# A change to a kernel

A Trainium2 kernel in raw Bass for eight cores. Each change is traced through the code before it is run; then its result is given, and at the end why.

## The inputs

From the reference program:

~~~python
D_MODEL = 2048
BATCH = 4
SEQ = 4096
DEPTH = 1
PLE_DIM = 256
D_FF = 4 * D_MODEL
EPS = 1e-6
GLA_HEADS = 4
GLA_KEY_W = D_MODEL // 4
GLA_VAL_W = D_MODEL // 2
GLA_DK = GLA_KEY_W // GLA_HEADS
GLA_DV = GLA_VAL_W // GLA_HEADS
GATE_RANK = 16
GATE_TAU = 16.0
CHUNK = 64
SB_W = D_MODEL // 2
SB_DH = 128
SB_HEADS = SB_W // SB_DH
SB_BLOCK = 128
IN_SPLITS = (GLA_KEY_W, GLA_KEY_W, GLA_VAL_W, GATE_RANK, GLA_VAL_W,
             SB_W, SB_W, SB_W, D_MODEL, D_MODEL)
IN_W = sum(IN_SPLITS)
kernel_name = "hybrid_gla_stickbreaking_gated_block"
def setup_inputs(seed: int = 0) -> dict:
    key = jax.random.key(seed)
    ks = jax.random.split(key, 20)
    def w(k, shape, fan_in):
        return jax.random.normal(k, shape, jnp.float32) * (fan_in ** -0.5)
    def gain(k, n):
        return 1.0 + 0.02 * jax.random.normal(k, (DEPTH, n), jnp.float32)
    return {
        "x": jax.random.normal(ks[0], (BATCH, SEQ, D_MODEL), jnp.float32),
        "p": jax.random.normal(ks[1], (DEPTH, BATCH, SEQ, PLE_DIM), jnp.float32),
        "norm_mix_pre": gain(ks[2], D_MODEL),
        "norm_mix_post": gain(ks[3], D_MODEL),
        "w_in": w(ks[4], (DEPTH, D_MODEL, IN_W), D_MODEL),
        "w_gate_up": w(ks[5], (DEPTH, GATE_RANK, GLA_KEY_W), GATE_RANK),
        "b_gate": 0.1 * jax.random.normal(ks[6], (DEPTH, GLA_KEY_W), jnp.float32),
        "gla_norm": gain(ks[7], GLA_DV),
        "w_branch_gla": w(ks[8], (DEPTH, GLA_VAL_W, D_MODEL), GLA_VAL_W),
        "w_branch_sb": w(ks[9], (DEPTH, SB_W, D_MODEL), SB_W),
        "w_out": w(ks[10], (DEPTH, D_MODEL, D_MODEL), D_MODEL),
        "norm_mlp_pre": gain(ks[11], D_MODEL),
        "norm_mlp_post": gain(ks[12], D_MODEL),
        "w_mlp_up": w(ks[13], (DEPTH, D_MODEL, D_FF), D_MODEL),
        "w_mlp_down": w(ks[14], (DEPTH, D_FF, D_MODEL), D_FF),
        "norm_ple": gain(ks[15], D_MODEL),
        "w_ple_gate": w(ks[16], (DEPTH, D_MODEL, D_MODEL), D_MODEL),
        "w_ple_proj": w(ks[17], (DEPTH, PLE_DIM, D_MODEL), PLE_DIM),
    }
~~~

## The kernel

This version passes the check below. Parts that the changes do not touch are left out, as marked.

~~~python
import numpy as np
import concourse.bass as bass
import concourse.mybir as mybir
from concourse.bass_utils import run_bass_kernel_spmd
from contextlib import ExitStack
F32 = mybir.dt.float32
BF16 = mybir.dt.bfloat16
AF = mybir.ActivationFunctionType
ALU = mybir.AluOpType
EPS = 1e-6
SCALE = float(128 ** -0.5)
NSLOT = 5
NA = 24
G_PRE, G_POST, G_MPRE, G_MPOST, G_PLE, G_GLA = 0, 16, 32, 48, 64, 80
class Counts:
    def __init__(self, nc, es, known):
        self.nc, self.es, self.known = nc, es, known
        self.sem, self.value, self.event = {}, {}, {}
    def get(self, name):
        if name not in self.sem:
            self.sem[name] = self.es.enter_context(self.nc.semaphore(name))
            self.value[name] = 0
        return self.sem[name]
    def sig(self, name, *keys):
        s = self.get(name)
        self.value[name] += 1
        for k in keys:
            self.event[k] = (name, self.value[name])
        return s, 1
    def dma(self, name, *keys):
        s = self.get(name)
        self.value[name] += 16
        for k in keys:
            self.event[k] = (name, self.value[name])
        return s, 16
    def at(self, *key):
        if self.known is None:
            return None
        return self.known[key]
class Queue:
    def __init__(self, eng, counts):
        self.eng, self.counts, self.had = eng, counts, {}
    def wait_ge(self, event):
        if event is not None:
            name, value = event
            if self.had.get(name, 0) < value:
                self.had[name] = value
                self.eng.wait_ge(self.counts.get(name), value)
class Plan:
    def __init__(self):
        self.items = []
        self.bank, self.before, self.in_bank = {}, {}, {}
        self.panels, self.panel_no, self.panel_end = [], {}, {}
        self.banks, self.turn = (0, 1, 2), 0
        self.late, self.att, self.aux = [], [], []
        self.att_rate = self.att_due = self.aux_rate = self.aux_due = 0.0
    def take(self, tile, bank=None):
        if bank is None:
            bank = self.banks[self.turn % len(self.banks)]
            self.turn += 1
        self.bank[tile] = bank
        self.before[tile] = self.in_bank.get(bank)
        self.in_bank[bank] = tile
    def use_panel(self, key, tile):
        if key not in self.panel_no:
            self.panel_no[key] = len(self.panels)
            self.panels.append(key)
        self.panel_end[self.panel_no[key]] = tile
    def put_att(self):
        for it in self.att.pop(0):
            if it[0] == "z":
                self.take(("z", it[1], it[2]), 3 + it[2] % 2)
            elif it[0] == "av" and it[8]:
                self.take(("head", it[1], it[3]), 5 + it[3] % 2)
            self.items.append(it)
    def some_att(self, n):
        for _ in range(min(n, len(self.att))):
            self.put_att()
    def put_aux(self):
        self.items.append(self.aux.pop(0))
    def step(self):
        for e in self.late:
            e[0] -= 1
        due = [e[1] for e in self.late if e[0] <= 0]
        self.late = [e for e in self.late if e[0] > 0]
        self.items += due
        self.att_due = self.att_due + self.att_rate if self.att else 0.0
        while self.att and self.att_due >= 1:
            self.att_due -= 1
            self.put_att()
        self.aux_due = self.aux_due + self.aux_rate if self.aux else 0.0
        while self.aux and self.aux_due >= 1:
            self.aux_due -= 1
            self.put_aux()
    def flush(self):
        while self.late:
            self.items.append(self.late.pop(0)[1])
    def tile(self, tile, atoms, keys, late=0):
        self.take(tile)
        for n, k in enumerate(keys):
            self.use_panel(k, tile + ("half",) if len(keys) == 2 and n == 0 else tile)
        for a in range(atoms):
            self.items.append(("mm", tile, a, a == atoms - 1))
            if late and a == atoms - 1:
                self.late.append([late - 1, ("plus", tile)])
                self.late.append([late, ("late", tile)])
            self.step()
    def small(self, tile, bank=None):
        self.take(tile, bank)
        self.items.append(tile)
    def attend(self, J):
        steps, n_kv = [], 0
        for h in range(8):
            for Jk in range(J, -1, -1):
                for hb in (1, 0):
                    for m in (3, 2, 1, 0):
                        m8 = 4 * hb + m
                        diag = Jk == J
                        steps.append((h, n_kv, m, 128 * (m8 // 2) if diag else 0, diag and m % 2 == 1, diag and m8 == 7, Jk == 0 and m8 == 0))
                    n_kv += 1
        out = [[("z", J, 0) + steps[0]]]
        for i, s in enumerate(steps):
            out.append([("c", J, i) + s] + ([("z", J, i + 1) + steps[i + 1]] if i + 1 < len(steps) else []))
            out.append([("av", J, i) + s])
        return out
    def prep(self, T):
        return [("x", T, c) for c in range(16)]
    def sums(self, T):
        self.small(("x_sum", T))
        self.small(("x_col", T))
    def assign_slots(self):
        free = [(i, None) for i in range(NSLOT)]
        self.slot, self.slot_before, self.load_at = [], [], {}
# ... lines 134 to 136 left out
        def load(where):
            while free and len(self.slot) < len(self.panels):
                s, n = free.pop(0)
                self.load_at.setdefault(where, []).append(len(self.slot))
                self.slot.append(s)
                self.slot_before.append(n)
        load(-1)
        for where, it in enumerate(self.items):
# ... lines 145 to 158 left out
def halves(J):
    return [(h, Jk, hb) for h in range(8) for Jk in range(J, -1, -1) for hb in (1, 0)]
def make_plan():
    P = Plan()
    put = P.items.append
# ... lines 164 to 170 left out
        for c, it in enumerate(P.prep(0)):
# ... lines 172 to 177 left out
    def proj(J, t):
        own = t == 1
        first = (J, t) == (0, 0)
        if first:
            first_tile()
        else:
            P.sums(2 * J + t)
            P.tile(("glr", J, t), 4, [])
        if J >= 2 and not own:
            for h in range(8):
                P.tile(("sk", J, t, h), 4, [("sk", h // 2, J, t)])
        for half in range(2):
            for blk in range(4):
                if half or not first:
                    P.tile(("gv", J, t, half, blk), 4, [("gv", 2 * half, J, t), ("gv", 2 * half + 1, J, t)])
            if half == 0:
                for blk in range(4):
                    P.small(("gl", J, t, blk))
        if own:
            for c in range(8):
                P.tile(("go", J, t, c), 4, [("go", c // 2, J, t)], late=2)
        for g in range(2):
            for h in (2 * g, 2 * g + 1):
                P.small(("bt", J, t, h))
            for h in (2 * g, 2 * g + 1):
                P.tile(("gk", J, t, h), 4, [("gk", g, J, t)])
            if own:
                for h in (2 * g, 2 * g + 1):
                    P.tile(("gq", J, t, h), 4, [("gq", g, J, t)])
        for blk in range(4):
            P.small(("ktr", J, t, blk))
        gla = []
        if own:
            for b in range(4):
                gla += [[("kv", J, 2 * b)], [("sc", J, 2 * b + 1)], [("o", J, 2 * b + 1)], [("ss", J, 2 * b + 1), ("kv", J, 2 * b + 1)], [], []]
        def gla_step():
            for it in gla.pop(0) if gla else []:
                if it[0] in ("sc", "ss"):
                    P.take(it, 3)
                else:
                    for b2 in range(2):
                        P.take(it + (b2,), (4 if it[0] == "kv" else 6) + b2)
                put(it)
        for h in range(8):
            if J < 2 or own:
                P.tile(("sk", J, t, h), 4, [("sk", h // 2, J, t)])
                gla_step()
        for half in range(2):
            for blk in range(4):
                P.tile(("sv", J, t, half, blk), 4, [("sv", 2 * half, J, t), ("sv", 2 * half + 1, J, t)])
                gla_step()
        if own:
            for h in range(8):
                P.tile(("sq", J, t, h), 4, [("sq", h // 2, J, t)])
                gla_step()
            put(("gla_end", J))
    def norm_tiles(J, w, tile):
        def stats(b):
            put(("nr", J, w, b))
            put(("nf", J, w, b))
        def turn(b):
            for half in range(2):
                P.small(("nt", J, w, b, half))
        for b in range(4):
            tile(b)
            if b >= 2:
                turn(b - 2)
            stats(b)
        P.some_att(4)
        turn(2)
        P.some_att(4)
        turn(3)
    def norm_rest(J, w, n):
        if n < 4:
            put(("nq", J, w, n))
    def dense(J):
        put(("load_r", J))
        put(("load_g", J, 0, 0))
        put(("load_g", J, 0, 1))
        for fp in range(8):
            for nm in ("ga", "gb"):
                for c in (2 * fp, 2 * fp + 1):
                    P.tile((nm, J, c), 4, [(nm, fp, J, 0)], late=2)
            for nm in ("ya", "yb"):
                for c in (2 * fp, 2 * fp + 1):
                    P.tile((nm, J, c), 2, [("br", fp, J, 0)])
        put(("load_x", J))
        for fc in range(4):
            def out_tile(b):
                if b == 1 and 0 < fc < 3:
                    put(("load_g", J, 0, fc + 1))
                P.tile(("out", J, fc, b), 4, [("out", 2 * fc, J, 0), ("out", 2 * fc + 1, J, 0)])
# ... lines 270 to 274 left out
        for q in range(4):
# ... lines 276 to 278 left out
            for i in range(16):
                P.tile(("up", J, q, i), 4, [("up", 8 * q + i // 2, J, 0)])
# ... lines 281 to 285 left out
            for fc in range(4):
                def dn_tile(b):
# ... lines 288 to 290 left out
                    P.tile(("dn", J, q, fc, b), 4, [("dn", 8 * q + 2 * fc, J, 0), ("dn", 8 * q + 2 * fc + 1, J, 0)])
# ... lines 292 to 307 left out
            P.aux, P.aux_rate = P.prep(2 * J + 4), 0.27
        before = None
        for fc in range(4):
            for b in range(4):
                norm_rest(J, 1, 4 * fc + b)
                P.tile(("pg", J, fc, b), 4, [("pg", 2 * fc, J, 0), ("pg", 2 * fc + 1, J, 0)], late=2)
                if before:
# ... lines 315 to 321 left out
            P.put_aux()
    for J in range(4):
        if J != 1:
            P.aux, P.aux_rate = P.prep(2 * J + 1), 0.15
            proj(J, 0)
        else:
            P.aux, P.aux_rate = P.prep(3), 0.15
            P.att, P.att_rate, P.att_due = P.attend(0), 1.25, 0.0
            proj(1, 0)
            while P.att:
                P.put_att()
# ... lines 333 to 340 left out
            continue
        P.banks = (0, 1, 2, 7)
        P.att = P.attend(J)
        P.att_rate, P.att_due = len(P.att) / 800.0, 0.0
        put(("att_begin", J))
        dense(J - 1)
        while P.att:
            P.put_att()
        P.banks = (0, 1, 2)
    P.banks = (0, 1, 2, 7)
# ... lines 351 to 353 left out
def program(nc, es, counts):
    sig, at = counts.sig, counts.at
    plan = make_plan()
    def dram(name, shape, dt=F32, kind="ExternalInput"):
        return nc.dram_tensor(name, shape, dt, kind=kind).ap()
    xs = dram("xs", [8, 128, 8192])
# ... lines 360 to 377 left out
    def sb(name, shape, dt):
        return es.enter_context(nc.sbuf_tensor(name, shape, dt))
    ring = [sb("ring%d" % i, [128, 4096], BF16) for i in range(NSLOT)]
    xst = [sb("xst%d" % i, [128, 512], F32) for i in range(4)]
    rb = [sb("rb%d" % i, [128, 512], F32) for i in range(2)]
    acc = sb("acc", [128, 512], F32)
    sqt = sb("sqt", [128, 512], F32)
    H = sb("H", [128, 2048], F32)
# ... lines 386 to 391 left out
    gains = sb("gains_sb", [128, 96], F32)
# ... lines 393 to 404 left out
    def carve(a, kb, shape, dt):
        nbytes = int(np.prod(shape[1:])) * (4 if dt == F32 else 2)
        lo = int(kb * 1024)
        v = area[a][0:shape[0], lo // 2: (lo + nbytes) // 2]
        if dt == F32:
            v = v.bitcast(F32)
        if len(shape) == 3:
            v = v.rearrange("p (a b) -> p a b", a=shape[1])
        elif len(shape) == 4:
            v = v.rearrange("p (a b c) -> p a b c", a=shape[1], b=shape[2])
        return v
    S = ("S0", "S1")
# ... lines 417 to 420 left out
    gst = [[carve(s, 24 + 2 * i, [128, 512], F32) for i in range(4)] for s in S]
# ... lines 422 to 429 left out
    gv = [carve("B", 8 * t, [128, 4, 1024], BF16) for t in range(2)]
# ... lines 431 to 444 left out
    silu_g = carve("W", 0, [128, 8, 512], BF16)
# ... lines 446 to 452 left out
    Ab = [carve("W", 8 + i, [128, 512], BF16) for i in range(2)]
    Kt = [carve("W", 10 + 2 * i, [128, 2, 256], BF16) for i in range(3)]
    Vt = [carve("W", 11 + 2 * i, [128, 2, 2, 128], BF16) for i in range(3)]
    rbg = carve("B", 16, [128, 512], F32)
    ps = [es.enter_context(nc.psum_tensor("ps%d" % i, [128, 512], F32)) for i in range(8)]
    def bank(tile):
        return ps[plan.bank[tile]]
    def on_act(tile):
        return tile[-1] % 2 == 0
    def hs_of(J, wh, b):
        return hs1[b % 2] if wh == 0 else hs2[J % 2][b]
    def res_of(J, wh, b):
        return (xb if wh == 0 else h1b)[J % 2][b]
    def r_col(T, blk):
        return st[:, 80 + 4 * (T % 2) + blk:81 + 4 * (T % 2) + blk]
    def ff(fc):
        return slice(512 * fc, 512 * fc + 512)
    def u_of(J, t):
        return (uO if t else uN)[J % 2]
    def panel(key):
        return ring[plan.slot[plan.panel_no[key]]]
    def dma_wait_panel(key):
        return at("panel", plan.panel_no[key])
    def psum_free(tile):
        return at("free", plan.before[tile]) if plan.before[tile] is not None else None
    def rb_read(T):
        J, t = T // 2, T % 2
        ev = [at("free", ("sk", J, t, h)) for h in range(8)] + [at("free", ("sv", J, t, 1, blk)) for blk in range(4)]
        if t:
            ev += [at("r_out", J)] + [at("free", ("sq", J, t, h)) for h in range(8)]
        return ev
    def tensor_program():
        pe = Queue(nc.tensor, counts)
        mm = nc.tensor.matmul
        for it in plan.items:
            kind = it[0]
            if kind == "mm":
# ... lines 490 to 495 left out
                if stage in ("gv", "sv"):
                    t, half, blk = tile[2:]
                    U = u_of(J, t)
# ... lines 499 to 503 left out
                elif stage == "glr":
                    t = tile[2]
                    U = u_of(J, t)
# ... lines 507 to 510 left out
                elif stage in ("ya", "yb"):
                    c = tile[2]
                    n = 8
                    O = oaT[J % 2] if stage == "ya" else qob[J % 2]
# ... lines 515 to 539 left out
                else:
                    c = tile[-1]
                    if stage in ("gk", "gq", "go", "sk", "sq"):
                        R = u_of(J, tile[2])
                        key = (stage, c // 2, J, tile[2])
                        pe.wait_ge(at("u", 2 * J + tile[2], 4 * a + 3))
                    elif stage in ("ga", "gb"):
                        R = uO[J % 2]
                        key = (stage, c // 2, J, 0)
                    else:
                        R = u2
# ... lines 551 to 565 left out
            elif kind == "x_mm":
# ... lines 567 to 570 left out
                for tl in tiles:
                    if tl[0] == "glr":
                        inst = mm(bank(tl)[0:16, :], wglr[:, c * 16:(c + 1) * 16], uN[0][:, c, :], start=c == 0, stop=c == 15)
                    else:
                        blk = tl[4]
                        pe.wait_ge(dma_wait_panel(key))
                        inst = mm(bank(tl)[:], uN[0][:, c, blk * 128:(blk + 1) * 128], panel(key)[:, (c % 8) * 512:(c % 8 + 1) * 512], start=c == 0, stop=c == 15)
                if c == 15:
                    inst.then_inc(*sig("pe_tile", *[("tile", tl) for tl in tiles]))
            elif kind == "x_sum":
                T = it[1]
# ... lines 582 to 585 left out
            elif kind == "x_col":
                T = it[1]
# ... lines 588 to 702 left out
    def scalar_program():
        ac = Queue(nc.scalar, counts)
        act = nc.scalar.activation
        ac.wait_ge(at("gains"))
        squares = []
        def squares_free(*keys):
            for k in squares:
                ac.wait_ge(at(*k))
            squares[:] = keys
        for it in plan.items:
            kind = it[0]
            if kind == "x":
                T, c = it[1:]
                src = xst[c % 4][:]
                ac.wait_ge(at("x_in", T, c))
                if c == 0:
                    ac.wait_ge(at("tile", ("x_col", T - 1)) if T else None)
                    act(out=acc[:], in_=src, func=AF.Square).then_inc(*sig("act_x", ("x_sqd", T, c)))
                else:
                    squares_free(("x_acc", T, c))
                    act(out=sqt[:], in_=src, func=AF.Square).then_inc(*sig("act_x", ("x_sqd", T, c)))
            elif kind == "x_sum":
                T = it[1]
# ... lines 726 to 732 left out
            elif kind == "x_col":
                T = it[1]
# ... lines 735 to 737 left out
                ac.wait_ge(at("c_ln", T))
                act(out=rc, in_=rc, func=AF.Exp, scale=-0.5).then_inc(*sig("act_x", ("x_rc", T)))
            elif kind == "held" and it[1][0] == "gv":
                gv_out(ac, it[1])
            elif kind == "mm" and it[3]:
# ... lines 743 to 747 left out
                elif stage == "go":
                    c = tile[3]
                    ac.wait_ge(at("go_z", J, c))
                    act(out=o[:], in_=gst[J % 2][c % 4], func=AF.Exp, scale=-1.0).then_inc(*sig("act_out", ("sig_e", tile)))
                elif stage == "sv" and on_act(tile):
                    t, half, blk = tile[2:]
                    ac.wait_ge(at("tile", tile))
                    ac.wait_ge(at("qd", J, t, 3) if t else at("ki", J, t, 3))
                    ac.wait_ge(at("x_rc", 2 * J + t))
                    act(out=vst[:, half, blk, :], in_=o[:], func=AF.Copy, scale=r_col(2 * J + t, blk)).then_inc(*sig("act_out", ("free", tile)))
                elif stage in ("ga", "gb"):
                    c = tile[2]
                    i = 4 * (c // 2 % 2) + 2 * (stage == "gb") + c % 2
                    ac.wait_ge(at("free", tile))
                    act(out=sg[i], in_=sg[i], func=AF.Exp, scale=-1.0).then_inc(*sig("act_out", ("sig_e", tile)))
                elif stage == "out":
                    fc, b = tile[2:]
# ... lines 765 to 780 left out
                        act(out=mB[b][:, ff(fc)], in_=o[:], func=AF.Copy, scale=st[:, 36 + b:37 + b]).then_inc(*sig("act_out", ("free", tile)))
                    if q == 3:
                        ac.wait_ge(at("free", tile))
# ... lines 784 to 793 left out
                    act(out=pt[J % 2][n % 4], in_=o[:], func=AF.Exp, scale=st[:, 36 + b:37 + b]).then_inc(*sig("act_out", ("free", tile), ("sig_e", tile)))
# ... lines 795 to 812 left out
            elif kind == "nq":
# ... lines 814 to 816 left out
                for fc in range(4):
                    squares_free(("h_sq_c", J, wh, b, fc))
                    act(out=junk[:], in_=mB[b][:, ff(fc)], func=AF.Square, scale=2048 ** -0.5, accum_out=st[:, 16 + 4 * b + fc:17 + 4 * b + fc]).then_inc(
                        *sig("act_norm", ("h_sq_c", J, wh, b, fc), *([("h_sq", J, wh, b)] if fc == 3 else [])))
                ac.wait_ge(at("h_sq", J, wh, b))
# ... lines 822 to 824 left out
                ac.wait_ge(at("hms_ln", J, wh, b))
                act(out=st[:, 48 + b:49 + b] if wh else st[:, 36 + b:37 + b], in_=st[:, 44 + b:45 + b], func=AF.Exp, scale=-0.5 if wh else -1.0).then_inc(*sig("act_norm", ("hr", J, wh, b) if wh else ("r2", J, wh, b)))
            elif kind == "late":
                tile = it[1]
                stage, J = tile[:2]
                if stage == "go":
                    t_ = bank(tile)[:]
                elif stage == "pg":
                    t_ = pt[J % 2][tile[3]]
                else:
                    t_ = sg[4 * (tile[2] // 2 % 2) + 2 * (stage == "gb") + tile[2] % 2]
                ac.wait_ge(at("sig_1", tile))
                act(out=t_, in_=t_, func=AF.Ln).then_inc(*sig("act_out", ("sig_l", tile)))
                ac.wait_ge(at("sig_l", tile))
                act(out=t_, in_=t_, func=AF.Exp, scale=-1.0).then_inc(*sig("act_out", ("sig", tile)))
            elif kind == "gl":
                J, t, blk = it[1:]
# ... lines 842 to 893 left out
    def gv_out(ac, tile):
        J, t, half, blk = tile[1:]
        if on_act(tile):
            ac.wait_ge(at("tile", tile))
            ac.wait_ge(at("y_out", J - 2, t) if J >= 2 else None)
            ac.wait_ge(at("x_rc", 2 * J + t))
            nc.scalar.activation(out=gv[t][:, blk, half * 512:(half + 1) * 512], in_=bank(tile)[:], func=AF.Copy, scale=r_col(2 * J + t, blk)).then_inc(*sig("act_out", ("free", tile)))
    def vector_program():
        dv = Queue(nc.vector, counts)
        V = nc.vector
        stt, tt = V.scalar_tensor_tensor, V.tensor_tensor
# ... lines 905 to 909 left out
        def gv_out_v(tile):
            J, t, half, blk = tile[1:]
            if not on_act(tile):
                dv.wait_ge(at("tile", tile))
                dv.wait_ge(at("y_out", J - 2, t) if J >= 2 else None)
                dv.wait_ge(at("x_rc", 2 * J + t))
                V.tensor_scalar(out=gv[t][:, blk, half * 512:(half + 1) * 512], in0=bank(tile)[:], scalar1=r_col(2 * J + t, blk), scalar2=None, op0=ALU.mult).then_inc(*sig("dve_out", ("free", tile)))
        def glr_out(tile):
            J, t = tile[1:]
            dv.wait_ge(at("tile", tile))
            dv.wait_ge(at("glr_ones", J, t))
            dv.wait_ge(at("x_r", 2 * J + t))
            tt(out=glrT1[0:16, :], in0=bank(tile)[0:16, :], in1=rb[t][0:16, :], op=ALU.mult).then_inc(*sig("dve_out", ("free", tile), ("glr", J, t)))
        for it in plan.items:
            kind = it[0]
            if kind == "x":
                T, c = it[1:]
                J, t = T // 2, T % 2
                if c == 0 and J >= 2:
                    dv.wait_ge(at("fin", J - 2, 15) if t else at("hs", J - 2, 1, 1, 1))
                    dv.wait_ge(at("tile", ("pg", J - 2, 3, 3)) if t else None)
                dv.wait_ge(at("x_in", T, c))
                V.tensor_scalar(out=u_of(J, t)[:, c, :], in0=xst[c % 4][:], scalar1=gains[:, G_PRE + c:G_PRE + c + 1], scalar2=None, op0=ALU.mult).then_inc(*sig("dve_x", ("u", T, c)))
                if c:
                    dv.wait_ge(at("x_sqd", T, c))
                    dv.wait_ge(at("x_acc", T, c - 1) if c > 1 else None)
                    tt(out=acc[:], in0=acc[:], in1=sqt[:], op=ALU.add).then_inc(*sig("dve_x", ("x_acc", T, c)))
            elif kind == "x_mm" and it[1] == 0:
                V.memset(glrT1[:], 1.0).then_inc(*sig("dve_out", ("glr_ones", 0, 0)))
            elif kind == "held":
                if it[1][0] == "gv":
# ... lines 941 to 951 left out
            elif kind == "mm" and it[3]:
# ... lines 953 to 959 left out
                elif stage in ("ga", "gb"):
# ... lines 961 to 964 left out
                    dv.wait_ge(at("r_in", J))
                    dv.wait_ge(at("gla_end", J + 1) if J < 3 else None)
                    dv.wait_ge(at("y", J, c - 4) if c >= 4 else None)
                    dv.wait_ge(at("y_out", J - 1, i // 4) if J else None)
                    tt(out=t_, in0=o[:], in1=rbg, op=ALU.mult).then_inc(*sig("dve_out", ("free", tile)))
                elif stage == "go":
                    c = tile[3]
                    dv.wait_ge(at("tile", tile))
                    dv.wait_ge(at("x_r", 2 * J + 1))
                    dv.wait_ge(at("silu", J, c - 4) if c >= 4 else None)
                    tt(out=gst[J % 2][c % 4], in0=o[:], in1=rb[1][:], op=ALU.mult).then_inc(*sig("dve_out", ("go_z", J, c)))
                elif stage == "gk":
                    t, h = tile[2:]
                    dv.wait_ge(at("tile", tile))
                    dv.wait_ge(at("enb", J, t, h))
                    dv.wait_ge(at("x_r", 2 * J + t))
                    tt(out=enb[h % 2], in0=enb[h % 2], in1=rb[t][:], op=ALU.mult).then_inc(*sig("dve_out", ("enbr", J, t, h)))
                    dv.wait_ge(at("enbr", J, t, h))
                    if t:
                        dv.wait_ge(at("tile", ("ktr", J, 0, 3)))
                    else:
                        dv.wait_ge(at("y_out", J - 2, 3) if J >= 2 else None)
                    tt(out=kiT[:, h, :], in0=o[:], in1=enb[h % 2], op=ALU.mult).then_inc(*sig("dve_out", ("free", tile), ("ki", J, t, h)))
                elif stage == "gq":
# ... lines 989 to 993 left out
                    stt(out=qdT[:, h, :], in0=o[:], scalar=SCALE, in1=eb[h % 2], op0=ALU.mult, op1=ALU.mult).then_inc(*sig("dve_out", ("free", tile), ("qd", J, t, h)))
# ... lines 995 to 1003 left out
                    tt(out=kst[:, h, :], in0=o[:], in1=rb[t][:], op=ALU.mult).then_inc(*sig("dve_out", ("free", tile)))
# ... lines 1005 to 1008 left out
                    V.tensor_scalar(out=vst[:, half, blk, :], in0=o[:], scalar1=r_col(2 * J + t, blk), scalar2=None, op0=ALU.mult).then_inc(*sig("dve_out", ("free", tile)))
# ... lines 1010 to 1013 left out
                    stt(out=qob[J % 2][:, h, :], in0=o[:], scalar=SCALE, in1=rb[1][:], op0=ALU.mult, op1=ALU.mult).then_inc(*sig("dve_out", ("free", tile), ("q", J, h)))
# ... lines 1015 to 1020 left out
                    tt(out=t_, in0=o[:], in1=t_, op=ALU.mult).then_inc(*sig("dve_out", ("free", tile)))
# ... lines 1022 to 1028 left out
                    tt(out=mB[b][:, ff(fc)], in0=o[:], in1=Gb[fc % 2][:], op=ALU.mult).then_inc(*sig("dve_out", ("free", tile), ("mg", J, 0, fc, b)))
# ... lines 1030 to 1034 left out
                    V.tensor_scalar(out=rt[i % 4], in0=o[:], scalar1=0.0, scalar2=None, op0=ALU.max).then_inc(*sig("dve_out", ("free", tile), ("rt", J, q, i)))
                elif stage == "dn":
                    q, fc, b = tile[2:]
                    if q or not on_act(tile):
# ... lines 1039 to 1044 left out
                        else:
                            dv.wait_ge(at("free", ("dn", J, q - 1, fc, b)))
                            inst = stt(out=mB[b][:, ff(fc)], in0=o[:], scalar=r2, in1=mB[b][:, ff(fc)], op0=ALU.mult, op1=ALU.add)
                        inst.then_inc(*sig("dve_out", ("free", tile)))
            elif kind == "plus":
                tile = it[1]
                stage, J = tile[:2]
                if stage == "go":
                    t_ = bank(tile)[:]
                elif stage == "pg":
                    t_ = pt[J % 2][tile[3]]
                else:
                    t_ = sg[4 * (tile[2] // 2 % 2) + 2 * (stage == "gb") + tile[2] % 2]
                dv.wait_ge(at("sig_e", tile))
                V.tensor_scalar(out=t_, in0=t_, scalar1=1e18, scalar2=1.0, op0=ALU.min, op1=ALU.add).then_inc(*sig("dve_out", ("sig_1", tile)))
            elif kind == "fg":
                J, fc, b = it[1:]
                dv.wait_ge(at("m_sq", J, 1, fc, b))
                dv.wait_ge(at("gain_in", J, 1, fc))
                tt(out=mB[b][:, ff(fc)], in0=mB[b][:, ff(fc)], in1=Gb[fc % 2][:], op=ALU.mult).then_inc(*sig("dve_norm", ("mg", J, 1, fc, b)))
            elif kind == "nt":
                J, wh, b, half = it[1:]
# ... lines 1067 to 1086 left out
            elif kind == "nq" and it[2]:
                J, wh, b = it[1:]
                dv.wait_ge(at("hr", J, wh, b))
                V.tensor_scalar(out=st[:, 36 + b:37 + b], in0=st[:, 48 + b:49 + b], scalar1=-1.0, scalar2=None, op0=ALU.mult).then_inc(*sig("dve_norm", ("r2", J, wh, b)))
            elif kind == "late" and it[1][0] == "go":
                tile = it[1]
                J, c = tile[1], tile[3]
                dv.wait_ge(at("sig", tile))
                dv.wait_ge(at("att_end", J - 1) if J else None)
                tt(out=silu_g[:, c, :], in0=bank(tile)[:], in1=gst[J % 2][c % 4], op=ALU.mult).then_inc(*sig("dve_out", ("free", tile), ("silu", J, c)))
            elif kind == "ktr":
                J, t, blk = it[1:]
                dv.wait_ge(at("tile", it))
                dv.wait_ge(at("y_out", J - 2, 2) if J >= 2 else None)
                V.tensor_copy(out=ktok[t][:, blk, :], in_=bank(it)[:].bitcast(BF16)[:, 0:512]).then_inc(*sig("dve_out", ("free", it), ("ktok", J, t, blk)))
            elif kind == "sc":
                J, m = it[1:]
# ... lines 1104 to 1137 left out
            elif kind == "gla_end":
                J = it[1]
# ... lines 1140 to 1167 left out
    def gpsimd_program():
        po = Queue(nc.gpsimd, counts)
        for b, lo in ((idb, 0), (negM, 128), (negUb, 256)):
            nc.gpsimd.dma_start(out=b[:], in_=consts_d[:, lo:lo + 128]).then_inc(*counts.dma("const_in", ("consts",)))
        nc.gpsimd.dma_start(out=wglr[:], in_=w_glr).then_inc(*counts.dma("const_in", ("consts",)))
        def load(n):
            name, i = plan.panels[n][:2]
            if plan.slot_before[n] is not None:
                po.wait_ge(at("tile", plan.panel_end[plan.slot_before[n]]))
            src = w_pp if name == "pp" else w[name][i]
            nc.gpsimd.dma_start(out=ring[plan.slot[n]][:], in_=src).then_inc(*counts.dma("panel_in%d" % plan.slot[n], ("panel", n)))
        for n in plan.load_at[-1]:
            load(n)
        for where, it in enumerate(plan.items):
            kind = it[0]
            if kind == "mm" and it[3]:
                tile = it[1]
                if tile[0] == "yb":
                    J, c = tile[1:]
                    i = 4 * (c // 2 % 2) + c % 2
                    po.wait_ge(at("free", tile))
                    po.wait_ge(at("v_out", J + 1, 1) if J < 3 else None)
                    po.wait_ge(at("k_out", J + 1, 1) if J < 3 else None)
                    po.wait_ge(at("tile", ("pg", J - 1, 3, 3)) if J else None)
                    nc.gpsimd.tensor_tensor(out=yT[:, c, :], in0=sg[i], in1=sg[i + 2], op=ALU.add).then_inc(*sig("pool_sum", ("y", J, c)))
            elif kind == "load_p":
                J = it[1]
                po.wait_ge(at("mg", J, 1, 2, 3))
                nc.gpsimd.dma_start(out=pT, in_=pp[J]).then_inc(*counts.dma("pT_in", ("pT", J)))
            for n in plan.load_at.get(where, ()):
                load(n)
    def sync_program():
        sy = Queue(nc.sync, counts)
        nc.sync.dma_start(out=xst[0][:], in_=xs[0, :, 0:512]).then_inc(*counts.dma("x_in0", ("x_in", 0, 0)))
        nc.sync.dma_start(out=gains[:], in_=gains_d).then_inc(*counts.dma("small_in", ("gains",)))
        for c in range(1, 4):
            nc.sync.dma_start(out=xst[c][:], in_=xs[0, :, c * 512:(c + 1) * 512]).then_inc(*counts.dma("x_in%d" % c, ("x_in", 0, c)))
        nc.sync.dma_start(out=triN[:], in_=consts_d[:, 384:512]).then_inc(*counts.dma("tri_in"))
        nc.sync.dma_start(out=maskC[:], in_=consts_d[:, 512:640]).then_inc(*counts.dma("tri_in", ("tri",)))
        def x_load(n):
            T, c = divmod(n, 16)
            if n >= 4:
                sy.wait_ge(at("u", (n - 4) // 16, (n - 4) % 16))
                sy.wait_ge(at("x_sqd", (n - 4) // 16, (n - 4) % 16))
            nc.sync.dma_start(out=xst[c % 4][:], in_=xs[T, :, c * 512:(c + 1) * 512]).then_inc(*counts.dma("x_in%d" % (c % 4), ("x_in", T, c)))
        def kv_load(J, n):
            h, Jk, hb = halves(J)[n]
            if n >= 3:
                sy.wait_ge(at("avd", J, 4 * (n - 3) + 3))
            sy.wait_ge(at("k_out", J, 1))
            sy.wait_ge(at("v_out", J, 1))
            nc.sync.dma_start(out=Kt[n % 3], in_=kcache[Jk, h, :, hb, :, :]).then_inc(*counts.dma("kv_in%d" % (n % 3)))
            nc.sync.dma_start(out=Vt[n % 3], in_=vcache[Jk, h, :, hb, :, :, :]).then_inc(*counts.dma("kv_in%d" % (n % 3), ("kv_load", J, n)))
        nc.sync.dma_start(out=wg1sb[:], in_=wg1).then_inc(*counts.dma("wg1_in", ("wg1", 0, 0)))
        for it in plan.items:
            kind = it[0]
            if kind == "x":
                n = 16 * it[1] + it[2] + 4
                if n < 128:
                    x_load(n)
            elif kind == "x_sum" and it[1] % 2:
                J = it[1] // 2
                sy.wait_ge(at("x_r", it[1]))
                nc.sync.dma_start(out=rd[J:J + 1, :], in_=rb[1][0:1, :]).then_inc(*counts.dma("r_stored", ("r_out", J)))
            elif kind == "load_r":
                J = it[1]
                sy.wait_ge(at("r_out", J))
                sy.wait_ge(at("gla_end", J + 1) if J < 3 else None)
                sy.wait_ge(at("y_out", J - 1, 2) if J else None)
                nc.sync.dma_start(out=rbg, in_=rd[J:J + 1, :].to_broadcast([128, 512])).then_inc(*counts.dma("r_in", ("r_in", J)))
            elif kind == "mm" and it[2] == 0 and it[1][0] == "glr":
                J, t = it[1][1:]
                if t:
                    sy.wait_ge(at("v_out", J, 0))
                elif J:
                    sy.wait_ge(at("v_out", J - 1, 1))
                    sy.wait_ge(at("tile", ("pg", J - 2, 3, 3)) if J >= 2 else None)
                    sy.wait_ge(at("nf", J - 2, 1, 3) if J >= 2 else None)
                nc.sync.dma_start(out=wg1sb[:], in_=wg1).then_inc(*counts.dma("wg1_in", ("wg1", J, t)))
            elif kind == "mm" and it[3] and it[1][0] == "sk":
                J, t, h = it[1][1:]
# ... lines 1249 to 1255 left out
            elif kind == "z" and it[2] == 0:
                J = it[1]
# ... lines 1258 to 1265 left out
            elif kind == "load_x":
                J = it[1]
# ... lines 1268 to 1303 left out
def build():
    known = None
    for _ in range(2):
        nc = bass.Bass("TRN2", target_bir_lowering=False)
        with ExitStack() as es:
            counts = Counts(nc, es, known)
            program(nc, es, counts)
        known = counts.event
    return nc
def _fm(W):
    K, N = W.shape
    return np.ascontiguousarray(W.reshape(K // 128, 128, N // 256, 256).transpose(2, 1, 0, 3).reshape(N // 256, 128, (K // 128) * 256))
def _tm(W):
    K, N = W.shape
    return np.ascontiguousarray(W.reshape(2, 8, 128, N // 512, 512).transpose(3, 0, 2, 1, 4).reshape(2 * (N // 512), 128, 4096))
# ... lines 1319 to 1338 left out
    gains = np.zeros((128, 96), np.float32)
# ... lines 1340 to 1354 left out
def _tokens(xb, c):
    blocks = xb.reshape(32, 128, -1)
    if c == 0:
        blocks = np.concatenate([np.zeros_like(blocks[:1]), blocks[:31]], 0)
    return blocks.reshape(4, 4, 2, 128, -1)
def _featmajor(t):
    return t.T.reshape(-1, 128, 512).transpose(1, 0, 2).reshape(128, -1)
def prep_core(inp, b, c):
    x = np.asarray(inp["x"], dtype=np.float32)
    p = np.asarray(inp["p"], dtype=np.float32)
    xb = _tokens(x[b], c)
    pb = _tokens(p[0, b], c)
    xs = np.stack([_featmajor(xb[j, :, t].reshape(512, 2048)) for j in range(4) for t in range(2)], 0)
    pp = np.stack([_featmajor(pb[j, :, 1].reshape(512, 256)) for j in range(4)], 0)
    xo = xb[:, :, 1].transpose(0, 2, 1, 3).reshape(4, 128, 8192)
    return {"xo": np.ascontiguousarray(xo), "xs": np.ascontiguousarray(xs), "pp": np.ascontiguousarray(pp)}
_CACHE = {}
# ... lines 1372 to 1391 left out
~~~

## The check

Each version is built for the chip and then run in the instruction-level simulator with its race detector on. The run must end, and the outputs must be finite and agree with the reference within bounds. A version can fail by a data race, a semaphore race, a deadlock, NaN or inf, wrong values, a read of memory that it has not written, or a refusal by the build. The simulator fills memory that was never written with NaN and refuses most reads of bytes that still belong to an earlier tile.

## Change 1, to the kernel above

~~~diff
--- before.py
+++ after.py
@@ -54,6 +54,7 @@
         self.banks, self.turn = (0, 1, 2), 0
         self.late, self.att, self.aux = [], [], []
         self.att_rate = self.att_due = self.aux_rate = self.aux_due = 0.0
+        self.att_wait = 0
     def take(self, tile, bank=None):
         if bank is None:
             bank = self.banks[self.turn % len(self.banks)]
@@ -73,9 +74,6 @@
             elif it[0] == "av" and it[8]:
                 self.take(("head", it[1], it[3]), 5 + it[3] % 2)
             self.items.append(it)
-    def some_att(self, n):
-        for _ in range(min(n, len(self.att))):
-            self.put_att()
     def put_aux(self):
         self.items.append(self.aux.pop(0))
     def step(self):
@@ -84,7 +82,10 @@
         due = [e[1] for e in self.late if e[0] <= 0]
         self.late = [e for e in self.late if e[0] > 0]
         self.items += due
-        self.att_due = self.att_due + self.att_rate if self.att else 0.0
+        if self.att_wait:
+            self.att_wait -= 1
+        elif self.att:
+            self.att_due += self.att_rate
         while self.att and self.att_due >= 1:
             self.att_due -= 1
             self.put_att()
@@ -240,18 +241,18 @@
                 P.small(("nt", J, w, b, half))
         for b in range(4):
             tile(b)
+            if b == 0:
+                rate, P.att_rate = P.att_rate, 0.0
             if b >= 2:
                 turn(b - 2)
             stats(b)
-        P.some_att(4)
         turn(2)
-        P.some_att(4)
         turn(3)
+        P.att_rate = rate
     def norm_rest(J, w, n):
         if n < 4:
             put(("nq", J, w, n))
     def dense(J):
-        put(("load_r", J))
         put(("load_g", J, 0, 0))
         put(("load_g", J, 0, 1))
         for fp in range(8):
@@ -308,6 +309,8 @@
             P.aux, P.aux_rate = P.prep(2 * J + 4), 0.27
         before = None
         for fc in range(4):
+            if fc == 1 and J < 3:
+                put(("load_r", J + 1))
             for b in range(4):
                 norm_rest(J, 1, 4 * fc + b)
                 P.tile(("pg", J, fc, b), 4, [("pg", 2 * fc, J, 0), ("pg", 2 * fc + 1, J, 0)], late=2)
@@ -322,11 +325,12 @@
             P.put_aux()
     for J in range(4):
         if J != 1:
-            P.aux, P.aux_rate = P.prep(2 * J + 1), 0.15
+            P.aux, P.aux_rate = P.prep(2 * J + 1), 0.19
             proj(J, 0)
         else:
-            P.aux, P.aux_rate = P.prep(3), 0.15
-            P.att, P.att_rate, P.att_due = P.attend(0), 1.25, 0.0
+            put(("load_r", 0))
+            P.aux, P.aux_rate = P.prep(3), 0.18
+            P.att, P.att_rate, P.att_due, P.att_wait = P.attend(0), 1.25, 0.0, 8
             proj(1, 0)
             while P.att:
                 P.put_att()
@@ -341,7 +345,7 @@
             continue
         P.banks = (0, 1, 2, 7)
         P.att = P.attend(J)
-        P.att_rate, P.att_due = len(P.att) / 800.0, 0.0
+        P.att_rate, P.att_due, P.att_wait = len(P.att) / 755.0, 0.0, 12
         put(("att_begin", J))
         dense(J - 1)
         while P.att:
@@ -453,7 +457,9 @@
     Ab = [carve("W", 8 + i, [128, 512], BF16) for i in range(2)]
     Kt = [carve("W", 10 + 2 * i, [128, 2, 256], BF16) for i in range(3)]
     Vt = [carve("W", 11 + 2 * i, [128, 2, 2, 128], BF16) for i in range(3)]
-    rbg = carve("B", 16, [128, 512], F32)
+    x0 = [carve("B", 2 * c, [128, 512], F32) for c in range(16)]
+    rbg = H[:, 1536:2048]
+    ge = [H[:, 512 * i:512 * i + 512] for i in range(3)]
     ps = [es.enter_context(nc.psum_tensor("ps%d" % i, [128, 512], F32)) for i in range(8)]
     def bank(tile):
         return ps[plan.bank[tile]]
@@ -463,6 +469,8 @@
         return hs1[b % 2] if wh == 0 else hs2[J % 2][b]
     def res_of(J, wh, b):
         return (xb if wh == 0 else h1b)[J % 2][b]
+    def x_src(T, c):
+        return xst[c % 4][:] if T else x0[c]
     def r_col(T, blk):
         return st[:, 80 + 4 * (T % 2) + blk:81 + 4 * (T % 2) + blk]
     def ff(fc):
@@ -573,7 +581,7 @@
                         inst = mm(bank(tl)[0:16, :], wglr[:, c * 16:(c + 1) * 16], uN[0][:, c, :], start=c == 0, stop=c == 15)
                     else:
                         blk = tl[4]
-                        pe.wait_ge(dma_wait_panel(key))
+                        pe.wait_ge(at("part", plan.panel_no[key], c % 8 // 2))
                         inst = mm(bank(tl)[:], uN[0][:, c, blk * 128:(blk + 1) * 128], panel(key)[:, (c % 8) * 512:(c % 8 + 1) * 512], start=c == 0, stop=c == 15)
                 if c == 15:
                     inst.then_inc(*sig("pe_tile", *[("tile", tl) for tl in tiles]))
@@ -713,7 +721,7 @@
             kind = it[0]
             if kind == "x":
                 T, c = it[1:]
-                src = xst[c % 4][:]
+                src = x_src(T, c)
                 ac.wait_ge(at("x_in", T, c))
                 if c == 0:
                     ac.wait_ge(at("tile", ("x_col", T - 1)) if T else None)
@@ -748,7 +756,8 @@
                 elif stage == "go":
                     c = tile[3]
                     ac.wait_ge(at("go_z", J, c))
-                    act(out=o[:], in_=gst[J % 2][c % 4], func=AF.Exp, scale=-1.0).then_inc(*sig("act_out", ("sig_e", tile)))
+                    ac.wait_ge(at("silu", J, c - 3) if c >= 3 else at("hs", J - 2, 1, 2, 1) if J >= 2 else None)
+                    act(out=ge[c % 3], in_=gst[J % 2][c % 4], func=AF.Exp, scale=-1.0).then_inc(*sig("act_out", ("sig_e", tile)))
                 elif stage == "sv" and on_act(tile):
                     t, half, blk = tile[2:]
                     ac.wait_ge(at("tile", tile))
@@ -828,7 +837,7 @@
                 tile = it[1]
                 stage, J = tile[:2]
                 if stage == "go":
-                    t_ = bank(tile)[:]
+                    t_ = ge[tile[3] % 3]
                 elif stage == "pg":
                     t_ = pt[J % 2][tile[3]]
                 else:
@@ -929,7 +938,7 @@
                     dv.wait_ge(at("fin", J - 2, 15) if t else at("hs", J - 2, 1, 1, 1))
                     dv.wait_ge(at("tile", ("pg", J - 2, 3, 3)) if t else None)
                 dv.wait_ge(at("x_in", T, c))
-                V.tensor_scalar(out=u_of(J, t)[:, c, :], in0=xst[c % 4][:], scalar1=gains[:, G_PRE + c:G_PRE + c + 1], scalar2=None, op0=ALU.mult).then_inc(*sig("dve_x", ("u", T, c)))
+                V.tensor_scalar(out=u_of(J, t)[:, c, :], in0=x_src(T, c), scalar1=gains[:, G_PRE + c:G_PRE + c + 1], scalar2=None, op0=ALU.mult).then_inc(*sig("dve_x", ("u", T, c)))
                 if c:
                     dv.wait_ge(at("x_sqd", T, c))
                     dv.wait_ge(at("x_acc", T, c - 1) if c > 1 else None)
@@ -972,7 +981,7 @@
                     dv.wait_ge(at("tile", tile))
                     dv.wait_ge(at("x_r", 2 * J + 1))
                     dv.wait_ge(at("silu", J, c - 4) if c >= 4 else None)
-                    tt(out=gst[J % 2][c % 4], in0=o[:], in1=rb[1][:], op=ALU.mult).then_inc(*sig("dve_out", ("go_z", J, c)))
+                    tt(out=gst[J % 2][c % 4], in0=o[:], in1=rb[1][:], op=ALU.mult).then_inc(*sig("dve_out", ("go_z", J, c), ("free", tile)))
                 elif stage == "gk":
                     t, h = tile[2:]
                     dv.wait_ge(at("tile", tile))
@@ -1050,7 +1059,7 @@
                 tile = it[1]
                 stage, J = tile[:2]
                 if stage == "go":
-                    t_ = bank(tile)[:]
+                    t_ = ge[tile[3] % 3]
                 elif stage == "pg":
                     t_ = pt[J % 2][tile[3]]
                 else:
@@ -1093,7 +1102,7 @@
                 J, c = tile[1], tile[3]
                 dv.wait_ge(at("sig", tile))
                 dv.wait_ge(at("att_end", J - 1) if J else None)
-                tt(out=silu_g[:, c, :], in0=bank(tile)[:], in1=gst[J % 2][c % 4], op=ALU.mult).then_inc(*sig("dve_out", ("free", tile), ("silu", J, c)))
+                tt(out=silu_g[:, c, :], in0=ge[c % 3], in1=gst[J % 2][c % 4], op=ALU.mult).then_inc(*sig("dve_out", ("silu", J, c)))
             elif kind == "ktr":
                 J, t, blk = it[1:]
                 dv.wait_ge(at("tile", it))
@@ -1176,8 +1185,10 @@
                 po.wait_ge(at("tile", plan.panel_end[plan.slot_before[n]]))
             src = w_pp if name == "pp" else w[name][i]
             nc.gpsimd.dma_start(out=ring[plan.slot[n]][:], in_=src).then_inc(*counts.dma("panel_in%d" % plan.slot[n], ("panel", n)))
-        for n in plan.load_at[-1]:
-            load(n)
+        for i in range(4):
+            for n in range(2):
+                nc.gpsimd.dma_start(out=ring[plan.slot[n]][:, 1024 * i:1024 * i + 1024], in_=w["gv"][n][:, 1024 * i:1024 * i + 1024]).then_inc(
+                    *counts.dma("part_in%d" % (4 * n + i), ("part", n, i)))
         for where, it in enumerate(plan.items):
             kind = it[0]
             if kind == "mm" and it[3]:
@@ -1194,19 +1205,22 @@
                 J = it[1]
                 po.wait_ge(at("mg", J, 1, 2, 3))
                 nc.gpsimd.dma_start(out=pT, in_=pp[J]).then_inc(*counts.dma("pT_in", ("pT", J)))
+            elif kind == "x" and it[1] == 0 and it[2] in (9, 11, 13):
+                po.wait_ge(at("u", 0, it[2] - 4))
+                load(plan.load_at[-1][it[2] // 2 - 2])
             for n in plan.load_at.get(where, ()):
                 load(n)
     def sync_program():
         sy = Queue(nc.sync, counts)
-        nc.sync.dma_start(out=xst[0][:], in_=xs[0, :, 0:512]).then_inc(*counts.dma("x_in0", ("x_in", 0, 0)))
+        nc.sync.dma_start(out=x0[0], in_=xs[0, :, 0:512]).then_inc(*counts.dma("x0_in0", ("x_in", 0, 0)))
         nc.sync.dma_start(out=gains[:], in_=gains_d).then_inc(*counts.dma("small_in", ("gains",)))
-        for c in range(1, 4):
-            nc.sync.dma_start(out=xst[c][:], in_=xs[0, :, c * 512:(c + 1) * 512]).then_inc(*counts.dma("x_in%d" % c, ("x_in", 0, c)))
+        for c in range(1, 16):
+            nc.sync.dma_start(out=x0[c], in_=xs[0, :, c * 512:(c + 1) * 512]).then_inc(*counts.dma("x0_in%d" % c, ("x_in", 0, c)))
         nc.sync.dma_start(out=triN[:], in_=consts_d[:, 384:512]).then_inc(*counts.dma("tri_in"))
         nc.sync.dma_start(out=maskC[:], in_=consts_d[:, 512:640]).then_inc(*counts.dma("tri_in", ("tri",)))
         def x_load(n):
             T, c = divmod(n, 16)
-            if n >= 4:
+            if n >= 20:
                 sy.wait_ge(at("u", (n - 4) // 16, (n - 4) % 16))
                 sy.wait_ge(at("x_sqd", (n - 4) // 16, (n - 4) % 16))
             nc.sync.dma_start(out=xst[c % 4][:], in_=xs[T, :, c * 512:(c + 1) * 512]).then_inc(*counts.dma("x_in%d" % (c % 4), ("x_in", T, c)))
@@ -1223,7 +1237,7 @@
             kind = it[0]
             if kind == "x":
                 n = 16 * it[1] + it[2] + 4
-                if n < 128:
+                if 16 <= n < 128:
                     x_load(n)
             elif kind == "x_sum" and it[1] % 2:
                 J = it[1] // 2
@@ -1232,8 +1246,7 @@
             elif kind == "load_r":
                 J = it[1]
                 sy.wait_ge(at("r_out", J))
-                sy.wait_ge(at("gla_end", J + 1) if J < 3 else None)
-                sy.wait_ge(at("y_out", J - 1, 2) if J else None)
+                sy.wait_ge(at("hs", J - 1, 1, 2, 1) if J else None)
                 nc.sync.dma_start(out=rbg, in_=rd[J:J + 1, :].to_broadcast([128, 512])).then_inc(*counts.dma("r_in", ("r_in", J)))
             elif kind == "mm" and it[2] == 0 and it[1][0] == "glr":
                 J, t = it[1][1:]
~~~

### Trace

1. The hunks in diff order.
 - `Plan`: adds `att_wait`, drops `some_att`, and `step` counts down before accruing `att_due`.
 - `norm_tiles`: `att_rate` is 0 from after tile 0 to the end, then restored.
 - `load_r` moves: J=0 before `proj(1, 0)`, J+1 in the pg loop of `dense(J)` at `fc == 1`. Rates 0.19, 0.18, 755 and waits 8 and 12 change.
 - Buffers: `x0` is 16 tiles in area B at 2c KiB, `rbg` is H columns 1536:2048, `ge` is three thirds of H columns 0:1536.
 - `x_src`: T=0 reads `x0`, later T reads `xst`.
 - PE `x_mm` waits on `part` events instead of `panel`.
 - go: the sigmoid chain runs in `ge`, and the PSUM bank is freed at `go_z`.
 - Pool: panels 0 and 1 arrive in four parts each on `part_in0..7`, and three panels load later.
 - Sync: sixteen `x0` loads on `x0_in0..15`, x loads skip n<16, and `load_r` waits only `r_out` and `hs(J-1,1,2,1)`.

2. Plan pacing. Can attention be lost? `while P.att: P.put_att()` remains after `proj(1, 0)` and after `dense(J - 1)`. In `norm_tiles`, `rate` is bound at b=0 and restored after `turn(3)`, so it is always bound. Items keep their relative order, z banks stay 3 and 4 and heads 5 and 6, and dense tiles use 0, 1, 2, 7. Pacing alters only the interleaving; `before` is computed from the actual take order.

3. `x0` extent. Each tile is 512*4 = 2048 bytes: c=0 at 0, c=7 at 14 KiB, c=15 at 30 to 32 KiB. The definition of area B is left out. Printed users are gv at 0..16 KiB and the old rbg at 16..18; the `y_out(.,0..3)` gates on gv[0], gv[1], ktok and kiT fit four 8 KiB quarters. The slice `lo // 2: (lo + nbytes) // 2` is not shown to overrun.

4. Who overwrites `x0`, and is each read ordered before it? Readers are the ACT squares and the DVE `tensor_scalar` for T=0. gv[0] writes wait `("tile", tile)`, whose matmuls consume u(0,0..15), and `x_rc(0)`, which follows the sum. The sum needs x_acc(0,15), and each x_acc waits `x_sqd` of its c; x_sqd(0,0) is an earlier count on the same `act_x`. So both readers precede gv. `glr_out` and gk wait `x_r(0)`, on the same chain. ktok waits a transpose of ki. The memset of `glrT1` comes early, but its place is not printed, so nothing shows it in B. Closed for the printed writers.

5. `xst` for T≥1. The item x(0,12) gives n=16, loading T=1 c=0 into xst[0]; x(0,15) gives n=19 into xst[3]. These four are first writes, so no wait is needed. n=20 waits u(1,0) and x_sqd(1,0), the readers of xst[0]. The last, n=127, waits u(7,11) and x_sqd(7,11). `x_in0` is raised for n=20 only after its first 16 was consumed. Each `x0_in` semaphore has one DMA of 16, so no mixed counts arise.

6. Panel parts. Chunk c reads columns (c%8)*512, and part c%8//2 covers 1024 columns: c=0,1 part 0; c=7 part 3; c=8 part 0 of the second panel; c=15 part 3. The loads use `w["gv"][0]` and `[1]` into slots 0 and 1. Does anybody still need `("panel", 0)`, which no longer exists? `if half or not first` excludes half 0 of the first tile from the ordinary path, so those panels are read by `x_mm`. `first_tile` is partly left out, so the registration order is not seen, but both passes would look up the same keys.

7. The remaining initial panels: 9//2-2 = 2, 11//2-2 = 3, 13//2-2 = 4. With NSLOT=5 all of `load_at[-1]` is covered once. Waits are u(0,5), u(0,7), u(0,9). Could Pool stall earlier on a reload of slot 0? That waits on a tile of `x_mm` 15, which needs only panels 0 and 1, already issued. No cycle.

8. go through `ge`. c=0: DVE writes gst[0], signals `go_z` and `free`; ACT reads gst and writes ge[0]; DVE adds after `sig_e`; ACT Ln and Exp follow `sig_1` and `sig_l`; DVE multiplies after `sig`. No engine touches the PSUM bank after `go_z`, so the early free is true. c=3 reuses ge[0] after silu(J,0); c=7 reuses ge[1] after silu(J,4). Deadlock? With late=2, entries 1 and 2 are decremented at once, so plus appears with the last atom and late one atom later, before tile c+3. gst reuse at c-4 remains. All operands are SBUF fp32 on ACT or DVE, which is legal.

9. `rbg` timing. load_r(0) waits r_out(0), raised from x_sum(1), earlier in the plan. In `dense(0)` load_r(1) follows `proj(1,1)`, so r_out(1) exists; in `dense(2)` load_r(3) is the last, and J=3 adds none. Readers of rbg(J) are ga/gb in dense(J), before its norms, so hs(J,1,2,1) also follows those reads. The dropped `gla_end` and `y_out` waits guarded B, which rbg has left. Sync blocked on hs does not block the norms, which precede it in the plan.

10. H against its other users. Columns 0:1536 and 1536:2048 keep `ge` of proj(J+2) clear of rbg(J+1). Is hs(J,1,2,1) the last use of H in dense(J), given block b=3? The lines that use H (1067 to 1086 and nearby) are left out. The existing gates use partial blocks also, such as `hs(J-2,1,1,1)` for uN, and `hs1[b % 2]` shows alternating blocks; an H used for even b would end at b=2. If b=3 used H, the load_r DMA could race. Printed lines do not show that use, so the question stays open without a fault.

11. First H writes: for J=0 and 1 `ge` has no wait, and H's printed norm use starts in dense(0), after proj(1,1). In dense(J) wh=0, any H writer follows out matmuls, which follow yT, hence the ga/gb reads of rbg.

12. Weighing. No certain fault is found; the traced chains close. The riskiest new access is the rbg DMA into H, held by `sy.wait_ge(at("hs", J - 1, 1, 2, 1) if J else None)`; its sufficiency for b=3 rests on lines left out, and a data race would be the first failure there. The forecast is a pass.

Verdict before the run: it passes the check (chance of passing: 73 in 100).

### Result

The version passed the check. It also gave the right result on a Trainium2 chip.

## Why change 1 passed

A near version failed with a semaphore race:

~~~text
SemaphoreRace: PE (I-46) waits for semaphore $102 panel_in0 >= 16, which can be met by Pool (I-43837) (incremented it to 16) and also by Pool (I-43843) (incremented it to 64): on hardware the wait may pass after either.
~~~

From that version to this one:

~~~diff
--- before.py
+++ after.py
@@ -1189,5 +1189,5 @@
             for n in range(2):
                 nc.gpsimd.dma_start(out=ring[plan.slot[n]][:, 1024 * i:1024 * i + 1024], in_=w["gv"][n][:, 1024 * i:1024 * i + 1024]).then_inc(
-                    *counts.dma("panel_in%d" % plan.slot[n], ("part", n, i), *([("panel", n)] if i == 3 else [])))
+                    *counts.dma("part_in%d" % (4 * n + i), ("part", n, i)))
         for where, it in enumerate(plan.items):
             kind = it[0]
~~~

The easiest place to break is the split of panels 0 and 1 into four DMAs each, issued with nothing waiting between them, while PE waits for each part separately: `pe.wait_ge(at("part", plan.panel_no[key], c % 8 // 2))`.

What keeps it right is `*counts.dma("part_in%d" % (4 * n + i), ("part", n, i))`. With n in 0..1 and i in 0..3 that gives eight names, `part_in0` to `part_in7`, and each receives one increment of 16. Only one DMA can satisfy a wait for 16.

The near version counted all four parts of a panel on `panel_in%d` of its slot, so part 0 was the value 16 and part 3 the value 64. The message shows PE waiting for `panel_in0 >= 16`, which Pool I-43837 and I-43843 can each meet. Likely these are i=0 and i=3 of n=0: the message names the values 16 and 64, not the parts.

The rule is in the message, and the Trainium skill's DMA page agrees: the engines of a DMA finish independently, so several DMAs in flight on one semaphore can fill a count before the awaited one has landed, and each in-flight slot that is awaited separately needs its own semaphore.

The sixteen `x0_in%d` loads follow the same pattern, one DMA per semaphore. The near version was not run on a chip here.

The trace in hindsight. The forecast was right, but the deciding point was only half reached. Step 1 lists `part_in0..7`, and step 5 says of the x loads "Each `x0_in` semaphore has one DMA of 16, so no mixed counts arise". Step 6 recounts columns and parts correctly but never asks that question of the eight part DMAs.

Two details of the trace are false, and the result did not turn on either. Step 8 says "All operands are SBUF fp32", but the multiply that signals `go_z` reads the PSUM tile as `in0=o[:]`, and `silu_g` is carved as BF16. Step 11 speaks of "H's printed norm use", but the printed lines use `H` only for `rbg` and `ge`.

Steps 3, 6, 9, 10 and 11 rested partly on left-out lines: the contents of area B, `first_tile`, the place of `proj(1,1)`, and the use of H by the norms, block 3 included. The simulator pass settles for this build that no race was reported in H or B; the chip run gave the right result.

To carry over. When one load is split into several DMAs in flight whose parts are awaited separately, check that each awaited part has its own semaphore, or that every increment of the shared one that the wait does not count is ordered after the wait or after the increments that it counts.
